# A change to a kernel

A Trainium2 kernel in raw Bass. Each change is traced through the code before it is run; then its result is given, and at the end why.

## The inputs

From the reference program:

~~~python
D_MODEL = 1024
BATCH = 1
SEQ = 256
DEPTH = 2
CONV_CH = D_MODEL // 2
CONV_WIDTH = 31
SB_HEADS = 8
SB_HEAD_DIM = 64
SB_WIDTH = SB_HEADS * SB_HEAD_DIM
Q_BLOCK = 128
EV_IN = 2 * CONV_CH + 3 * SB_WIDTH
EV_OUT_IN = CONV_CH + SB_WIDTH
LRU_WIDTH = D_MODEL
LRU_BLOCKS = 8
LRU_BLOCK_SIZE = LRU_WIDTH // LRU_BLOCKS
LRU_CONV_WIDTH = 4
LRU_C = 8.0
N_GROUPS = 4
EXPERTS_PER_GROUP = 4
N_EXPERTS = N_GROUPS * EXPERTS_PER_GROUP
TOP_K = 2
GROUP_SCORE_K = 2
D_FF_EXPERT = 512
MOE_BLOCK = 128
N_EVEN = (DEPTH + 1) // 2
N_ODD = DEPTH // 2
EPS = 1e-6
HEAD_DIM = 64
D_ATTN = 512
N_ATTN_HEADS = D_ATTN // HEAD_DIM
D_SGU = 512
N_SGU_GROUPS = 4
SGU_GROUP_DIM = D_SGU // N_SGU_GROUPS
CHUNK = 128
D_MIX = D_ATTN + D_SGU
D_IN = 3 * D_ATTN + 2 * D_SGU
D_FF = 2816
DILATED_PATTERNS = ((128, 1), (512, 4), (2048, 16))
ROPE_THETA = 500000.0
ROPE_DIM = HEAD_DIM // 4
NEG_INF = -1e30
_first_inputs = second_inputs
_narrow_inputs = second_inputs
_drawn_inputs = setup_inputs
def setup_inputs(seed=0):
    out = dict(first_inputs(seed))
    for name, value in second_inputs(seed + 1).items():
        if name != "x":
            out[name + "_2"] = value
    return out
def setup_inputs(seed=0):
    import zlib
    import numpy as np
    out = dict(_drawn_inputs(seed))
    spreads = {}
    factors = {'od_rg_b': 8.0, 'od_ig_b': 3.741}
    for name, (base, spread) in spreads.items():
        noise = np.random.default_rng([zlib.crc32(name.encode()), seed]).standard_normal(out[name].shape)
        drawn = base * np.exp(spread * noise) if base else spread * noise
        out[name] = __import__('jax').numpy.asarray(drawn.astype(out[name].dtype))
    for name, factor in factors.items():
        out[name] = (out[name] * factor).astype(out[name].dtype)
    return out
~~~

## The kernel

This version passes the check below. Parts that the changes do not touch are left out, as marked.

~~~python
from contextlib import ExitStack
import numpy as np
import concourse.bass as bass
from concourse import mybir
F32 = mybir.dt.float32
F32R = mybir.dt.float32r
ALU = mybir.AluOpType
ACT = mybir.ActivationFunctionType
X = mybir.AxisListType.X
T = 256
D = 1024
KC = D // 128
NE = 16
DFF = 2816
EPS = 1e-6
CAP = 128
# ... lines 17 to 22 stand in the diff
SHAPES = {
    "x": (1, T, D), "c": (1, D), "mod_w": (2, D, 6 * D), "mod_b": (2, 6 * D),
    "mix_norm_g": (2, D), "ffn_norm_g": (2, D), "ev_in_w": (1, D, 2560), "ev_dw_w": (1, 31, 512),
    "ev_dw_b": (1, 512), "ev_ln_g": (1, 512), "ev_ln_b": (1, 512), "ev_q_g": (1, 64), "ev_k_g": (1, 64),
    "ev_out_w": (1, D, D), "od_in_w": (1, D, 2 * D), "od_conv_w": (1, 4, D), "od_conv_b": (1, D),
    "od_rg_w": (1, 8, 128, 128), "od_rg_b": (1, D), "od_ig_w": (1, 8, 128, 128), "od_ig_b": (1, D),
    "od_lam": (1, D), "od_out_w": (1, D, D), "router_w": (D, NE), "router_b": (NE,),
    "ex_w1": (2, NE, D, 512), "ex_w3": (2, NE, D, 512), "ex_w2": (2, NE, 512, D),
    "norm_ffn1_2": (2, D), "ffn1_w_gate_2": (2, D, DFF), "ffn1_w_up_2": (2, D, DFF),
    "ffn1_w_down_2": (2, DFF, D), "norm_mix_2": (2, D), "w_in_2": (2, D, 2560),
    "sgu_ln_g_2": (2, 512), "sgu_ln_b_2": (2, 512), "sgu_w_2": (2, 4, 128, 128), "sgu_b_2": (2, 4, 128),
    "out_norm_attn_2": (2, 512), "out_norm_sgu_2": (2, 512), "w_out_2": (2, D, D),
    "norm_ffn2_2": (2, D), "ffn2_w_gate_2": (2, D, DFF), "ffn2_w_up_2": (2, D, DFF),
    "ffn2_w_down_2": (2, DFF, D), "final_norm_2": (D,),
}
def constants():
    p = np.arange(128)[:, None]
    f = np.arange(128)[None, :]
    out = {
        "ident": p == f,
        "ones": np.ones((128, 128)),
# ... lines 44 to 49 stand in the diff
    cnt, neg = [], []
    for th in range(2):
        q = th * 128 + p
        k = np.arange(T)[None, :]
        n = (np.abs(q - k) <= 64).astype(np.float32) + ((q - k) % 4 == 0) + ((q - k) % 16 == 0)
        cnt.append(n)
        neg.append(np.where(n > 0, 0.0, NEG))
    out["cnt"] = np.concatenate(cnt, 1)
    out["neg"] = np.concatenate(neg, 1)
    inv = np.float32(500000.0) ** (-np.arange(0, 16, 2, dtype=np.float32) / np.float32(16))
    ang = np.concatenate([(th * 128 + p).astype(np.float32) * inv[None, :] for th in range(2)], 1)
    out["cos"] = np.cos(ang.astype(np.float32))
    out["sin"] = np.sin(ang.astype(np.float32))
    i = np.arange(4)[:, None]
    j = np.arange(4)[None, :]
    out["first"] = np.broadcast_to((j < i).astype(np.float32).reshape(1, 16), (128, 16))
    out["eps"] = np.full((128, 1), EPS)
    return {n: np.ascontiguousarray(a, dtype=np.float32) for n, a in out.items()}
EVEN_MODS = ((0, 2), (0, 3), (0, 4), (0, 5), (1, 0), (1, 1))
ODD_MODS = ((1, 2), (1, 3), (1, 4), (1, 5))
def weight_plan():
    plan = []
    def by_cols(name, idx, rows, c0, n, split=True):
        kg = min(GRAN // n, rows // 128)
        for r in range(0, rows // 128, kg):
            plan.append(((name, idx, r * 128, c0), split, kg, n))
    def by_rows(name, idx, r0, k):
        kg = min(2, k)
# ... lines 78 to 80 left out
        for half in range(2):
            by_cols("mod_w", (l,), D, v * D + half * 512, 512, False)
    def square(name, idx, c0=0, n=2):
        for half in range(n):
# ... lines 85 to 121 left out
class Queue:
    def __init__(self, name, chained):
        self.name, self.chained = name, chained
        self.items, self.sem, self.n, self.last = [], None, 0, None
    def stage(self, sem):
        self.sem, self.n = sem, 0
    def add(self, fn, waits, signal=True, chain=None):
        waits = list(waits)
        if (self.chained if chain is None else chain) and self.last is not None:
            waits.append(self.last)
        tok = None
        if signal:
            self.n += 1
            tok = (self.sem, self.n)
            self.last = tok
        self.items.append((fn, waits, self.sem if signal else None, 1))
        return tok
    def enter(self, flag, tok, sem):
        self.items.append(("if", flag, [tok, self.last], None))
        self.kept = (self.sem, self.n, self.last)
        self.sem, self.n, self.last = sem, 0, None
    def leave(self):
        self.items.append((None, [self.last], None, 0))
        self.items.append(("end", None, None, None))
        self.sem, self.n, self.last = self.kept
    def add_dma(self, fn, waits, sem, value):
        self.items.append((fn, list(waits), sem, 16))
        return (sem, value)
    def emit(self, eng):
        self.run(eng, iter(self.items), {})
    def run(self, eng, items, seen):
        def wait(waits):
            for w in waits:
# ... lines 155 to 160 left out
        for item in items:
# ... lines 162 to 169 left out
            fn, waits, sem, inc = item
            wait(waits)
            if fn is None:
                continue
            ins = fn(eng)
            if sem is not None:
                ins.then_inc(sem, inc)
class Bank:
    def __init__(self, t):
# ... lines 179 to 185 stand in the diff
        base = [(nc.sbuf_base + 63) // 64 * 64]
        def sb(name, *shape, dt=F32, at=None):
            where = base[0] if at is None else at
            t = nc.alloc_sbuf_tensor_at(name, [128, *shape], dt, offset=where)
            if at is None:
                base[0] += (4 * int(np.prod(shape)) + 63) // 64 * 64
            return t
        def sem(name):
            return ctx.enter_context(nc.semaphore(name))
        PE, AC, VE, PO, SP = Queue("pe", False), Queue("act", True), Queue("dve", True), Queue("pool", True), Queue("sp", False)
        def stage(name):
            MARKS.append((name, PE.mm))
            for q in (PE, AC, VE, PO):
                q.stage(sem(f"s_{q.name}_{name}"))
        PE.mm = PE.inside = 0
        def pe(fn, *w, sig=False):
            PE.mm += PE.inside == 0
            return PE.add(fn, w, signal=sig)
# ... lines 204 to 207 left out
        def po(fn, *w):
            return PO.add(fn, w)
        def mm(o, lhsT, rhs, start, stop, *w, sig=False):
            return pe(lambda e: e.matmul(o, lhsT, rhs, start=start, stop=stop, skip_group_check=True), *w, sig=sig)
# ... lines 212 to 215 left out
        def tr(o, i, *w, sig=False):
            return pe(lambda e: e.transpose(o, i, ident), *w, sig=sig)
        def act(o, i, func, *w, **kw):
            return ac(lambda e: e.activation(o, i, func, **kw), *w)
        def tt(o, a, b, op, *w, chain=None):
            return ve(lambda e: e.tensor_tensor(o, a, b, op), *w, chain=chain)
        def ts(o, a, s1, s2, op0, op1, *w, chain=None):
            if s2 is None:
                return ve(lambda e: e.tensor_scalar(o, a, s1, None, op0), *w, chain=chain)
            return ve(lambda e: e.tensor_scalar(o, a, s1, s2, op0, op1), *w, chain=chain)
        def stt(o, a, s, b, op0, op1, *w, chain=None):
            return ve(lambda e: e.scalar_tensor_tensor(out=o, in0=a, scalar=s, in1=b, op0=op0, op1=op1), *w, chain=chain)
        def red(o, i, op, *w):
            return ve(lambda e: e.tensor_reduce(o, i, X, op), *w)
        def recip(o, i, *w):
            return ve(lambda e: e.reciprocal(o, i), *w)
        def vcopy(o, i, *w):
            return ve(lambda e: e.tensor_copy(o, i), *w)
        def bc(ap, n, axis=1):
            a = ap.unsqueeze(axis)
            shape = list(a.shape)
            shape[axis] = n
            return a.to_broadcast(shape)
        consts = {n: a.shape[1] for n, a in constants().items()}
        cst = sb("cst", sum(consts.values()))
        C, at = {}, 0
# ... lines 242 to 244 left out
        ident, ones = C["ident"], C["ones"]
        eps = C["eps"]
        xres = sb("xres", 2, D)
        hT = [sb(f"hT{i}", KC, T, dt=F32R) for i in "hl"]
        at = base[0]
# ... lines 250 to 254 left out
        rows = sb("rows", 4, 128)
        cols = sb("cols", 4, 128)
        crow = sb("crow", 128)
        identr = sb("identr", 128, dt=F32R)
# ... lines 259 to 263 left out
        small = sb("small", 512)
# ... lines 265 to 278 left out
        raws = [(sb(f"raw{i}", GRAN), sem(f"s_raw{i}")) for i in range(NRAW)]
        pairs = [[sb(f"pair{i}{n}", GRAN, dt=F32R) for n in "hl"] for i in range(NPAIR)]
        assert base[0] <= nc.sbuf_usable_end, base[0]
        banks = [Bank(ctx.enter_context(nc.psum_tensor(f"bank{i}", [128, 512], F32))) for i in range(8)]
        def region(at, *shape):
            n = int(np.prod(shape))
            a = arena[:, at:at + n]
            if len(shape) == 1:
                return a
            names = "abcd"[:len(shape)]
# ... lines 289 to 295 stand in the diff
                n = src.shape[0]
                AC.add_dma(lambda e, at=at, n=n, src=src: e.dma_start(rows[at:at + n, k, :], src), [], s_rows, 0)
                row_tile.n += 16
                at += n
            return at
        row_tile.n = 0
        def flat(name):
            a = A[name]
            k = len(a.shape)
            if k == 1:
                return a.rearrange("(k p) -> k p", p=128)
# ... lines 307 to 315 stand in the diff
                                       "norm_ffn1_2", "norm_mix_2", "sgu_b_2", "out_norm_attn_2")])
        n3 = row_tile(3, [flat(n) for n in ("out_norm_sgu_2", "norm_ffn2_2")])
        t_rows = (s_rows, row_tile.n)
        t_x = AC.add_dma(lambda e: e.dma_start(xres[:, :, :], A["x"].rearrange("a (t p) d -> p (a t) d", p=128)),
                         [], s_x, 16)
        nbc = 0
        for dst, src in ((qkg[:, 0, :], A["ev_q_g"][0, :]), (qkg[:, 1, :], A["ev_k_g"][0, :]),
                         (rb[:, :], A["router_b"])):
            AC.add_dma(lambda e, dst=dst, src=src: e.dma_start(dst, src.partition_broadcast(128)), [], s_bc, 0)
            nbc += 16
        AC.add_dma(lambda e: e.dma_start(rw[:, :, :], A["router_w"].rearrange("(k p) n -> p k n", p=128)),
                   [], s_bc, 0)
        t_bc = (s_bc, nbc + 16)
        plan = weight_plan()
        grans = [Granule() for _ in plan]
        at_raw, at_pair, at_take = [0], [0], [0]
        pair_of, raw_free = [], []
        def source(key):
            name, idx, r0, c0 = key
# ... lines 335 to 340 left out
        def issue():
# ... lines 342 to 349 left out
            key, split, k, n = plan[i]
# ... lines 351 to 354 left out
            else:
                name, idx, r0, c0 = key
# ... lines 357 to 371 left out
        def convert():
# ... lines 373 to 377 left out
            if m >= NPAIR:
                w = grans[splits[m - NPAIR]].free
                if w is None:
                    return False
            _, _, k, n = plan[i]
            t = raws[i % NRAW][0][:, 0:k * n]
            hi, lo = (p[:, 0:k * n] for p in pairs[m % NPAIR])
            a = ac(lambda e: e.activation(hi, t, ACT.Copy), grans[i].raw, *w)
            cut = int(k * n * share[0]) // 128 * 128
            v = [tt(lo[:, cut:], t[:, cut:], hi[:, cut:].bitcast(F32), ALU.subtract, a)]
            if cut:
                v.append(po(lambda e: e.tensor_tensor(lo[:, 0:cut], t[:, 0:cut], hi[:, 0:cut].bitcast(F32), ALU.subtract), a))
            grans[i].tok = v
            grans[i].views = [shape_of(p, k, n) for p in pairs[m % NPAIR]]
            raw_free[i] = v
            at_pair[0] += 1
            return True
# ... lines 395 to 402 stand in the diff
            g = grans[i]
            g.split, g.k, g.n = plan[i][1:]
            if not g.split:
                g.tok, g.views = [g.raw], [shape_of(raws[i % NRAW][0], g.k, g.n)]
            def release(tok):
                g.free = [tok]
                if not g.split:
# ... lines 410 to 419 stand in the diff
            i = turns.get(key, 0)
            turns[key] = i + 1
            return banks[among[i % len(among)]]
        def take(b):
            w, b.free = b.free, []
            return w
        def free(b, *toks):
            b.free = b.free + [t for t in toks if t is not None]
        def pair(t, *idx):
            return [x[idx] for x in t]
        def tok_major(src, name, idx, c0, bs, *waits, rows=D):
            ws = [take(b) for b in bs]
            K = rows // 128
            for r, g in weight(name, idx, rows, c0, 512):
                for th, b in enumerate(bs):
                    for c in range(g.k):
                        t = mm3(b.t[:, :], [x[:, r + c, th * 128:(th + 1) * 128] for x in src],
                                [x[:, c, :] for x in g.views], r + c == 0, r + c == K - 1,
                                *g.tok, *waits, *ws[th], sig=c == g.k - 1)
                    bs[th].done = t
                g.release(t)
            return [b.done for b in bs]
        def chan_major(src, name, idx, c0, n, bs, *waits):
            ws = [take(b) for b in bs]
            for r, g in weight(name, idx, D, c0, n):
                for f in range(n // 128):
                    o = bs[f // 2].t[:, (f % 2) * T:(f % 2 + 1) * T]
                    for c in range(g.k):
                        t = mm3(o, [x[:, c, f * 128:(f + 1) * 128] for x in g.views], [x[:, r + c, :] for x in src],
                                r + c == 0 and f % 2 == 0, r + c == KC - 1,
                                *g.tok, *waits, *ws[f // 2], sig=c == g.k - 1)
                    bs[f // 2].done = t
                g.release(t)
            return [b.done for b in bs]
        def split(dst, src, *w):
            a = act(dst[0], src, ACT.Copy, *w)
# ... lines 456 to 463 stand in the diff
            for th in range(2):
# ... lines 465 to 478 stand in the diff
                    a = act(hi, b.t[:, 0:T], ACT.Copy, t, *waits, *state.get("hT_free", []), scale=scale[:, c:c + 1])
                    e = stt(lo, b.t[:, 0:T], scale[:, c:c + 1], hi.bitcast(F32), ALU.mult, ALU.subtract, a)
                elif c % 2:
                    e = act(o, b.t[:, 0:T], ACT.Identity, t, *waits, scale=scale[:, c:c + 1], bias=shift[:, c:c + 1])
                else:
                    e = ts(o, b.t[:, 0:T], scale[:, c:c + 1], shift[:, c:c + 1], ALU.mult, ALU.add, t, *waits)
                    e0 = e
                free(b, e)
                if pairs and shift is not None and c % 4 == 3:
                    h4 = slice(c - 3, c + 1)
                    e = split(pair(hT, slice(None), h4), hf[:, h4, :], e, e0, *state.get("hT_free", []))
            state["arena"] = t
            state["hT"] = [e] if pairs else [e, e0]
# ... lines 492 to 505 stand in the diff
        c_dw = cols[:, 1, 0:124].rearrange("p (t k) -> p t k", k=4)
        c_dwb = cols[:, 1, 124:128]
        c2, at2 = {}, 0
        for n, w in (("ln_g", 4), ("ln_b", 4), ("cw", 32), ("cb", 8), ("rgb", 8), ("igb", 8), ("lam", 8),
                     ("ffn1", 16), ("mix", 16), ("sgub", 8), ("attn", 8)):
# ... lines 511 to 523 stand in the diff
                self.todo = [(l, v, half) for l, v in vectors for half in range(2)]
                self.bs, self.n, self.turns, self.tok = bs, 0, None, {}
            def turn(self):
                if self.turns is None:
                    return
                l, v, half, b, a, row, slot = self.turns
                self.turns = None
                for f in range(4):
                    t = pe(lambda e, f=f: e.transpose(b.t[:, f:f + 1], row[0:1, f * 128:(f + 1) * 128], ident[0:1, 0:1]),
# ... lines 533 to 535 left out
                o = modc[:, l, k, 4 * half:4 * half + 4]
                t = tt(o, b.t[:, 0:4], c_modb[:, l, v, 4 * half:4 * half + 4], ALU.add, t, t_cols)
# ... lines 538 to 543 left out
            def half(self):
                l, v, half = self.todo.pop(0)
# ... lines 546 to 574 left out
            def fill(self, n):
                for _ in range(min(n, len(self.todo))):
                    self.half()
            def finish(self):
                self.fill(99)
                self.turn()
        gn = [0, 0]
        def residual(name, idx, gate, *waits):
            done = []
            for nh in range(2):
                bs = [bank(4, 5, 6, 7) for _ in range(2)]
                tb = tok_major(catT, name, idx, nh * 512, bs, *waits)
                for th in range(2):
                    b, t = bs[th], tb[th]
                    o = xres[:, th, nh * 512:(nh + 1) * 512]
                    if gate is None:
                        t2 = tt(o, b.t[:, :], o, ALU.add, t)
                        free(b, t2)
                    else:
                        tmp = acc[:, th, nh * 512:(nh + 1) * 512]
                        t2 = tt(tmp, b.t[:, :], gate[:, nh * 512:(nh + 1) * 512], ALU.mult, t)
                        free(b, t2)
                        t2 = tt(o, o, tmp, ALU.add)
# ... lines 598 to 601 left out
        class Feed:
            def __init__(self):
                self.pending, self.n, self.last_u = None, 0, {}
            def down(self):
                w2, us, buf, nf, first, last, evac = self.pending
                self.pending = None
                name, idx, r0 = w2
# ... lines 609 to 623 left out
            def group(self, w1, w3, w2, c0, nf, first, last, evac):
# ... lines 625 to 629 left out
                t3 = chan_major(hT, *w3, c0, nf * 128, b3)
# ... lines 631 to 643 left out
            def finish(self):
                self.down()
        feed = Feed()
        def moe(l, k):
# ... lines 648 to 723 left out
            bA, bB, bC, bD = banks[0:4]
# ... lines 725 to 734 left out
            def gather(p, half, bs):
                g = G[p % 2]
                for i, b in enumerate(bs):
# ... lines 738 to 748 left out
                    a = act(hi, bv, ACT.Copy, t, *(state.get("hT_free", []) if p == 0 else []))
# ... lines 750 to 752 left out
            def turn_hot(e):
                b = bB
                w = take(b)
                g, gt = G[e // 2 % 2][:, :, e % 2 * CAP:(e % 2 + 1) * CAP], GT[e % 3]
                for th in range(2):
                    mm(b.t[0:CAP, 256:258], g[:, th, :], gr[:, th, e, :], th == 0, th == 1, t_gr, got["G", e // 2], *w)
                for th in range(2):
                    t = pe(lambda q, th=th: q.transpose(b.t[0:CAP, th * 128:(th + 1) * 128].bitcast(F32R), g[:, th, :],
                                                        identr[:, :]), *w, t_idr, sig=True)
                got["turned", e] = t
                a = act(gt[0:CAP, :, :].rearrange("p a b -> p (a b)"), b.t[0:CAP, 0:256], ACT.Copy, t,
                        got.get(("scattered", e - 3)))
# ... lines 765 to 773 stand in the diff
                    g.release(t)
                return t
            def turn_hidden(e):
                w = take(bA)
                uf = got["uf", e][0]
                for f in range(4):
                    t = pe(lambda q, f=f: q.transpose(bA.t[:, f * CAP:(f + 1) * CAP], uf[0:CAP, f * 128:(f + 1) * 128],
                                                      ident[0:CAP, 0:CAP]), *w, got["uf", e][1], sig=f == 3)
                hi, lo = (x[:, :, :].rearrange("p f c -> p (f c)") for x in ug)
                a = act(hi, bA.t[:, 0:4 * CAP], ACT.Copy, t, *(state["cat_free"] if e == 0 else []))
# ... lines 784 to 786 left out
            def down(e):
                ws = [take(bC), take(bD)]
# ... lines 789 to 804 left out
            def scatter(e):
                for i in range(4):
                    th, nh = i // 2, i % 2
                    b = banks[4 + i]
                    w = take(b) if e == 0 else []
                    gt = GT[e % 3][0:CAP, th, :]
                    for n in range(2):
                        t = mm(b.t[:, :], gt, yg[n][0:CAP, nh * 512:(nh + 1) * 512], e == 0 and n == 0, e == NE - 1 and n == 1,
# ... lines 813 to 815 left out
            one_hot(0)
            gather(0, 0, (bC, bD))
            gather(0, 1, (bA, bB))
            turn_hot(0)
            for e in range(NE):
# ... lines 821 to 833 stand in the diff
                if e + 1 < NE:
                    turn_hot(e + 1)
                if e:
                    scatter(e - 1)
                down(e)
            scatter(NE - 1)
            state["hT_free"] = [t3]
            state["cat_free"] = [got["scattered", NE - 1]]
            for i in range(4):
                th, nh = i // 2, i % 2
                b = banks[4 + i]
                o, x = acc[:, th, nh * 512:(nh + 1) * 512], xres[:, th, nh * 512:(nh + 1) * 512]
# ... lines 846 to 853 left out
        def overflow(l, gate_row, late, t_flag):
            f1 = flag[0:1, 0:1]
            s_w = [sem(f"s_over_w{l}{i}") for i in range(4)]
            PE.inside = 1
            for q in (PE, AC, VE):
                q.enter(f1, t_flag, sem(f"s_over_{q.name}{l}"))
# ... lines 860 to 915 left out
        mods = Mods(((0, 0), (0, 1)), (banks[0], banks[1]))
# ... lines 917 to 941 left out
        def taps():
            for k in range(31):
                for c in range(4):
                    if k == 0:
                        cur[c] = ts(u[:, c, :], upad[:, c, 0:T], c_dw[:, 0, c:c + 1], c_dwb[:, c:c + 1], ALU.mult, ALU.add,
                                    t_u, t_pad, t_cols, chain=False)
# ... lines 948 to 955 left out
        mods = Mods(EVEN_MODS, (banks[6], banks[7]))
        conv(5)
        tq = {}
        for n, (name, dst) in enumerate((("q", qs), ("k", ks), ("v", vs))):
            bs = [bank(0, 1, 2, 3) for _ in range(2)]
# ... lines 961 to 1051 left out
        for ch in range(4):
# ... lines 1053 to 1055 left out
            c0 = (ch % 2) * T
# ... lines 1057 to 1064 left out
            if ch % 2:
# ... lines 1066 to 1068 left out
                t_o = tt(lo, bv, hi.bitcast(F32), ALU.subtract, a)
# ... lines 1070 to 1102 left out
        if stop not in ("even", "moe0"):
# ... lines 1104 to 1127 left out
            for half in range(2):
                bs = [bank(4, 5, 6, 7) for _ in range(2)]
# ... lines 1130 to 1147 left out
            for half in range(2):
                bs = [bank(4, 5, 6, 7) for _ in range(2)]
                tb = chan_major(hT, "od_in_w", (0,), half * 512, 512, bs)
                for i, b in enumerate(bs):
                    ch = half * 4 + 2 * i
# ... lines 1153 to 1155 left out
            mods = Mods(ODD_MODS, (banks[6], banks[7]))
            txc = [split(pair(catT, slice(None), slice(4 * i, 4 * i + 4)), xc[:, 4 * i:4 * i + 4, :], cur[4 * i + 3],
                         *state["cat_free"]) for i in range(2)]
            g = take_weight("gates")
            for ch in range(8):
                for n, (dst, bias) in enumerate(((rr, "rgb"), (ii, "igb"))):
                    b = bank(0, 1, 2, 3)
                    t = mm3(b.t[:, 0:T], [x[:, 8 * n + ch, :] for x in g.views], [x[:, ch, :] for x in catT], True, True,
                            *g.tok, txc[ch // 4], *take(b), sig=True)
                    a = act(dst[:, ch, :], b.t[:, 0:T], ACT.Sigmoid, t, bias=c2[bias][:, ch:ch + 1])
# ... lines 1166 to 1175 stand in the diff
                ts(xb8[:, h4, :], tn[:, h4, :], 1.0, None, ALU.add, None, t_a)
# ... lines 1177 to 1182 stand in the diff
                    ve(lambda e, ch=ch: e.tensor_tensor_scan(tn[:, ch, :], rr[:, ch, :], ii[:, ch, :], 0.0, ALU.mult, ALU.add))
# ... lines 1184 to 1189 stand in the diff
        if stop not in ("even", "moe0", "odd"):
            moe(1, 1)
        def mixer2(l):
            u_ = region(0, 2, 512)
            g_ = region(1024, 2, 512)
# ... lines 1195 to 1199 left out
            Px = region(7168, 4, 512)
            PT = region(9216, 4, 512)
            o_ = region(11264, 2, 512)
            lng, lnb = acc[:, 0, 0:512], acc[:, 0, 512:1024]
            wsT = acc[:, 1, 0:512].rearrange("p (g t) -> p g t", g=4)
            wsr = acc[:, 1, 512:1024].rearrange("p (g t) -> p g t", g=4)
            s_l = sem(f"s_sgu{l}")
            wx = [*state["x"], state["arena"]]
            AC.add_dma(lambda e: e.dma_start(lng, A["sgu_ln_g_2"][l, :].partition_broadcast(128)), wx, s_l, 0)
            AC.add_dma(lambda e: e.dma_start(lnb, A["sgu_ln_b_2"][l, :].partition_broadcast(128)), wx, s_l, 0)
            AC.add_dma(lambda e: e.dma_start(wsr, A["sgu_w_2"][l].rearrange("g t s -> t g s")), wx, s_l, 0)
            t_l = (s_l, 48)
# ... lines 1212 to 1218 stand in the diff
                    free(bs[th], tq[n, th])
                state["hT_free"] = [tb[1]]
            proj(0, q, ACT.Copy)
            proj(1, k, ACT.Copy)
            proj(2, v, ACT.Copy)
            b = bank(4, 5, 6, 7)
            w = take(b)
            for g in range(4):
                t = tr(b.t[:, g * 128:(g + 1) * 128], wsr[:, g, :], t_l, *w, sig=True)
            t_ws = act(wsT, b.t[:, :].rearrange("p (g t) -> p g t", g=4), ACT.Copy, t)
            free(b, t_ws)
            cs = [bc(C[n].rearrange("p (t f) -> p t f", t=2), 8, 2) for n in ("cos", "sin")]
            tT = {}
            for n, dst, dT in ((0, q, qT), (1, k, kT)):
# ... lines 1233 to 1241 left out
                for pr in range(2):
                    b = bank(0, 1, 2, 3)
                    w = take(b)
                    for a2 in range(2):
                        for th in range(2):
                            c = pr * 2 + a2
                            tp = tr(b.t[:, a2 * T + th * 128:a2 * T + (th + 1) * 128],
                                    dst[:, th, c * 128:(c + 1) * 128], t, *w, sig=True)
                    tp = act(dT[:, pr * 2:pr * 2 + 2, :], b.t[:, :].rearrange("p (a n) -> p a n", a=2), ACT.Copy, tp)
                    free(b, tp)
            t_qk = tp
            nm, den = small[:, 64:80], small[:, 80:96]
            jobs = [(th, par, j) for th in range(2) for par in range(2) for j in range(2)]
            tz = {}
# ... lines 1256 to 1262 stand in the diff
                           m == 0, m == 1, t_qk, *w, sig=m == 1)
                tz[n] = (b, t)
            tp_ = {}
            def soft(n):
                th, par, j = jobs[n]
                b, t = tz[n]
                P = Px[:, n % 4, :].rearrange("p (m k) -> p m k", m=2)
                neg = bc(C["neg"][:, th * T:(th + 1) * T], 2)
                cnt = bc(C["cnt"][:, th * T:(th + 1) * T], 2)
                t = stt(P, b.t[:, :].rearrange("p (m k) -> p m k", m=2), 0.125, neg, ALU.mult, ALU.add, t, tt4.get(n % 4))
# ... lines 1273 to 1275 left out
                for m in range(2):
                    t = act(P[:, m, :], P[:, m, :], ACT.Exp, t, bias=nn[:, m:m + 1])
                tp_[n] = (t, P, cnt)
            def weigh(n):
                t, P, cnt = tp_[n]
                t = tt(P, P, cnt, ALU.mult, t)
                red(den[:, 2 * n:2 * n + 2], P, ALU.add)
# ... lines 1283 to 1288 stand in the diff
                w = take(b)
                P = Px[:, n % 4, :]
                for i in range(4):
                    t = tr(b.t[:, i * 128:(i + 1) * 128], P[:, i * 128:(i + 1) * 128], tp_[n], *w, sig=True)
                tt4[n % 4] = t
                t = act(PT[:, n % 4, :], b.t[:, :], ACT.Copy, t, tpv.get(n % 4))
# ... lines 1295 to 1298 left out
            def pv(n):
                th, par, j = jobs[n]
                b = ob[th]
                w = take(b) if firsts[th] else []
                for m in range(2):
                    h = 2 * (2 * j + m) + par
                    for kb in range(2):
                        i = m * 2 + kb
                        t = mm(b.t[:, h * 64:(h + 1) * 64], PT[:, n % 4, i * 128:(i + 1) * 128], v[:, kb, h * 64:(h + 1) * 64],
                               firsts[th], kb == 1, tpt[n], tq[2, 1], *w, sig=i == 3)
# ... lines 1309 to 1323 stand in the diff
            turnP(7)
            pv(6)
            pv(7)
            t_den = recip(den, den)
            for th in range(2):
                for par in range(2):
                    o4 = o_[:, th, :].rearrange("p (c two d) -> p c two d", two=2, d=64)[:, :, par, :]
                    b4 = ob[th].t[:, :].rearrange("p (c two d) -> p c two d", two=2, d=64)[:, :, par, :]
                    dd = den[:, 8 * th + 4 * par:8 * th + 4 * par + 4]
# ... lines 1333 to 1369 stand in the diff
                b = bank(0, 1, 2, 3)
                w = take(b)
                cc = c % 4
                for th in range(2):
                    tp = tr(b.t[:, th * 128:(th + 1) * 128], src[:, th, cc * 128:(cc + 1) * 128], t, *w,
                            sig=th == 1)
                g = col[:, l * 4 + cc:l * 4 + cc + 1]
                hi, lo = pair(catT, slice(None), c)
                a = act(hi, b.t[:, 0:T], ACT.Copy, tp, *state["cat_free"], scale=g)
                e = stt(lo, b.t[:, 0:T], g, hi.bitcast(F32), ALU.mult, ALU.subtract, a)
# ... lines 1380 to 1383 left out
        if stop is None or stop not in order:
            c_f1 = c2["ffn1"].rearrange("p (l k) -> p l k", l=2)
# ... lines 1386 to 1404 left out
        s_out, s_fin = sem("s_out"), sem("s_fin")
        dst = out.rearrange("a (t p) d -> p (a t) d", p=128)
        if stop is not None:
            SP.add_dma(lambda e: e.dma_start(dst, xres[:, :, :]), state["x"], s_out, 16)
            SP.items.append((None, [(s_out, 16)], None, 0))
        else:
            fin = region(0, D)
            td = AC.add_dma(lambda e: e.dma_start(fin, A["final_norm_2"].partition_broadcast(128)),
                            [state["arena"]], s_fin, 16)
            xn = region(12288, 2, D)
# ... lines 1415 to 1423 stand in the diff
        @block.sync
        def _(eng):
            SP.emit(eng)
        @block.gpsimd
        def _(eng):
            PO.emit(eng)
        @block.scalar
        def _(eng):
            AC.emit(eng)
        @block.vector
        def _(eng):
            VE.emit(eng)
        @block.tensor
        def _(eng):
            PE.emit(eng)
def build(nc, stop=None):
    A = {}
    for n, shape in SHAPES.items():
        A[n] = nc.dram_tensor(f"in_{n}", shape, F32, kind="ExternalInput").ap()
    k = constants()
    width = sum(a.shape[1] for a in k.values())
    A["constants"] = nc.dram_tensor("in_constants", (128, width), F32, kind="ExternalInput").ap()
# ... lines 1446 to 1456 left out
~~~

## The check

Each version is built for the chip and then run in the instruction-level simulator with its race detector on. The run must end, and the outputs must be finite and agree with the reference within bounds. A version can fail by a data race, a semaphore race, a deadlock, NaN or inf, wrong values, a read of memory that it has not written, or a refusal by the build. The simulator fills memory that was never written with NaN and refuses most reads of bytes that still belong to an earlier tile.

## Change 1, to the kernel above

~~~diff
--- before.py
+++ after.py
@@ -17,6 +17,7 @@
 NRAW = 3
 MARKS = []
 SHARE = 0.25
+MIX_AT = (1, 3, 5, 7)
 NPAIR = 3
 GRAN = 2048
 NEG = -1e30
@@ -44,6 +45,7 @@
         "ntri": -(p >= f).astype(np.float32),
         "nones": -np.ones((128, 128)),
         "below": p < f,
+        "minushalf": np.full((128, 16), -0.5),
         "iota": np.broadcast_to(f, (128, 128)),
         "negdiag": np.where(p < f, 0.0, NEG),
     }
@@ -179,7 +181,7 @@
         self.t, self.free = t, []
 class Granule:
     def __init__(self):
-        self.free = None
+        self.free = self.raw = self.tok = None
 def program(nc, A, out, stop=None):
     ctx = ExitStack()
     with ctx:
@@ -289,7 +291,11 @@
             return a.rearrange(f"p ({' '.join(names)}) -> p {' '.join(names)}", **dict(zip(names, shape)))
         s_cst, s_x, s_rows, s_bc = sem("s_cst"), sem("s_x"), sem("s_rows"), sem("s_bc")
         s_g = [sem("s_g0"), sem("s_g1")]
-        t_cst = AC.add_dma(lambda e: e.dma_start(cst[:, :], A["constants"]), [], s_cst, 16)
+        crow8 = crow[0:8, :]
+        s_c = sem("s_c")
+        t_c0 = AC.add_dma(lambda e: e.dma_start(crow8, A["c"].rearrange("a (k p) -> (a k) p", p=128)), [], s_c, 16)
+        t_id = AC.add_dma(lambda e: e.dma_start(cst[:, 0:128], A["constants"][:, 0:128]), [], s_c, 32)
+        t_cst = AC.add_dma(lambda e: e.dma_start(cst[:, 128:], A["constants"][:, 128:]), [], s_cst, 16)
         def row_tile(k, parts):
             at = 0
             for src in parts:
@@ -307,9 +313,6 @@
             if k == 2:
                 return a.rearrange("a (k p) -> (a k) p", p=128)
             return a.rearrange("a b (k p) -> (a b k) p", p=128)
-        crow8 = crow[0:8, :]
-        AC.add_dma(lambda e: e.dma_start(crow8, flat("c")), [], s_rows, 0)
-        row_tile.n += 16
         row_tile(0, [flat(n) for n in ("mix_norm_g", "ffn_norm_g", "mod_b")])
         row_tile(1, [flat(n) for n in ("ev_dw_w", "ev_dw_b")])
         row_tile(2, [flat(n) for n in ("ev_ln_g", "ev_ln_b", "od_conv_w", "od_conv_b", "od_rg_b", "od_ig_b", "od_lam",
@@ -395,8 +398,9 @@
         def advance():
             while issue() or convert():
                 pass
-        def take_weight(*key):
-            advance()
+        def take_weight(*key, ahead=True):
+            if ahead or grans[at_take[0]].raw is None or (plan[at_take[0]][1] and grans[at_take[0]].tok is None):
+                advance()
             i = at_take[0]
             assert plan[i][0] == key, (plan[i][0], key)
             at_take[0] += 1
@@ -410,10 +414,10 @@
                     raw_free[i] = [tok]
             g.release = release
             return g
-        def weight(name, idx, rows, c0, n):
+        def weight(name, idx, rows, c0, n, hold=False):
             kg = min(GRAN // n, rows // 128)
             for r in range(0, rows // 128, kg):
-                yield r, take_weight(name, idx, r * 128, c0)
+                yield r, take_weight(name, idx, r * 128, c0, ahead=not (hold and r + kg == rows // 128))
         turns = {}
         def bank(*among):
             key = among
@@ -456,8 +460,9 @@
             return tt(dst[1], src, dst[0].bitcast(F32), ALU.subtract, a)
         state = {"x": [t_x, t_x], "hT": None, "cat": []}
         def rstd(at, n, of, *w):
-            a = act(small[:, at:at + n], small[:, at:at + n], ACT.Sqrt, *w, scale=1.0 / of, bias=eps)
-            return recip(small[:, at + n:at + 2 * n], small[:, at:at + n], a)
+            t = ts(small[:, at:at + n], small[:, at:at + n], 1.0 / of, EPS, ALU.mult, ALU.add, *w)
+            return po(lambda e: e.tensor_tensor(small[:, at + n:at + 2 * n], small[:, at:at + n], C["minushalf"][:, 0:n],
+                                                ALU.pow), t, t_cst)
         def norm_T(scale, shift, *waits, pairs=True):
             xn = region(12288, 2, D)
             tl = []
@@ -465,14 +470,17 @@
                 tl.append(act(xn[:, th, :], xres[:, th, :], ACT.Square, *state["x"], state["arena"],
                               accum_out=small[:, th:th + 1]))
             r = rstd(0, 2, D, tl[-1])
-            ts_ = [ts(xn[:, 0, :], xres[:, 0, :], small[:, 2:3], None, ALU.mult, None, r),
-                   act(xn[:, 1, :], xres[:, 1, :], ACT.Copy, r, scale=small[:, 3:4])]
+            ts_ = {}
+            for half in range(2):
+                h5 = slice(512 * half, 512 * half + 512)
+                ts_[0, half] = ts(xn[:, 0, h5], xres[:, 0, h5], small[:, 2:3], None, ALU.mult, None, r)
+                ts_[1, half] = act(xn[:, 1, h5], xres[:, 1, h5], ACT.Copy, r, scale=small[:, 3:4])
             hf = region(10240, KC, T)
             for c in range(KC):
                 b = bank(0, 1, 2, 3)
                 w = take(b)
                 for th in range(2):
-                    t = tr(b.t[:, th * 128:(th + 1) * 128], xn[:, th, c * 128:(c + 1) * 128], *w, ts_[th], sig=th == 1)
+                    t = tr(b.t[:, th * 128:(th + 1) * 128], xn[:, th, c * 128:(c + 1) * 128], *w, ts_[th, c // 4], sig=th == 1)
                 o = hf[:, c, :]
                 if shift is None:
                     hi, lo = pair(hT, slice(None), c)
@@ -492,14 +500,6 @@
             return [e]
         stage("pre")
         state["arena"] = None
-        t_cols = []
-        for k in range(4):
-            n = (128, 128, 120, n3)[k]
-            b = bank(0, 1, 2, 3)
-            t = pe(lambda e, b=b, k=k, n=n: e.transpose(b.t[:, 0:n], rows[0:n, k, :], ident[0:n, 0:n]),
-                   t_rows, t_cst, *take(b), sig=True)
-            t_cols = vcopy(cols[:, k, 0:n], b.t[:, 0:n], t)
-            free(b, t_cols)
         c_mix = cols[:, 0, 0:16].rearrange("p (l k) -> p l k", l=2)
         c_ffn = cols[:, 0, 16:32].rearrange("p (l k) -> p l k", l=2)
         c_modb = cols[:, 0, 32:128].rearrange("p (l v k) -> p l v k", l=2, v=6)
@@ -511,13 +511,21 @@
             c2[n] = cols[:, 2, at2:at2 + w]
             at2 += w
         c2["sgu"], c2["ffn2"] = cols[:, 3, 0:8], cols[:, 3, 8:24]
-        t_idr = vcopy(identr[:, :], ident, t_cst)
-        t = act(crow8, crow8, ACT.Silu, t_rows)
+        t_idr = vcopy(identr[:, :], ident, t_id)
+        t = act(crow8, crow8, ACT.Silu, t_id)
         b = bank(0, 1, 2, 3)
-        t = pe(lambda e, b=b: e.transpose(b.t[:, 0:8], crow8, ident[0:8, 0:8]), t, *take(b), sig=True)
+        t = pe(lambda e, b=b: e.transpose(b.t[:, 0:8], crow8, ident[0:8, 0:8]), t, t_id, *take(b), sig=True)
         t_cond = vcopy(condT[:, :], b.t[:, 0:8], t)
         free(b, t_cond)
         t_cbc = vcopy(cbc[:, :, :], bc(condT[:, :], 128, 2), t_cond)
+        t_cols = []
+        for k in range(4):
+            n = (128, 128, 120, n3)[k]
+            b = bank(0, 1, 2, 3)
+            t = pe(lambda e, b=b, k=k, n=n: e.transpose(b.t[:, 0:n], rows[0:n, k, :], ident[0:n, 0:n]),
+                   t_rows, t_cst, *take(b), sig=True)
+            t_cols = vcopy(cols[:, k, 0:n], b.t[:, 0:n], t)
+            free(b, t_cols)
         mrow = acc[:, 0, :].rearrange("p (a n) -> p a n", a=2)
         class Mods:
             def __init__(self, vectors, bs):
@@ -765,9 +773,9 @@
                 v = red(gg[0:CAP, e:e + 1], b.t[0:CAP, 256:258], ALU.add, a)
                 free(b, v)
                 got["GT", e], got["gg", e] = a, v
-            def rows_times(name, e, b, *waits):
+            def rows_times(name, e, b, *waits, hold=False):
                 w = take(b)
-                for r, g in weight(name, (l, e), D, 0, 512):
+                for r, g in weight(name, (l, e), D, 0, 512, hold):
                     for c in range(g.k):
                         t = mm3(b.t[0:CAP, :], [x[:, r + c, e % 2 * CAP:(e % 2 + 1) * CAP] for x in xg[e // 2 % 2]], [x[:, c, :] for x in g.views],
                                 r + c == 0, r + c == KC - 1, *g.tok, *waits, *w, sig=c == g.k - 1)
@@ -821,13 +829,14 @@
                 if e % 2 == 0 and e + 2 < NE:
                     one_hot(e // 2 + 1)
                 t1 = rows_times("ex_w1", e, bA, got["x", e // 2])
-                t3 = rows_times("ex_w3", e, bB)
+                t3 = rows_times("ex_w3", e, bB, hold=True)
                 uf = region(13056, 512)
                 a = act(uf[0:CAP, :], bA.t[0:CAP, :], ACT.Silu, t1, t3)
                 free(bA, a)
                 v = tt(uf[0:CAP, :], uf[0:CAP, :], bB.t[0:CAP, :], ALU.mult, a, t3)
                 free(bB, v)
                 got["uf", e] = (uf, v)
+                advance()
                 if e // 2 + 1 < NE // 2:
                     gather(e // 2 + 1, e % 2, (bC, bD))
                 turn_hidden(e)
@@ -1166,10 +1175,11 @@
                     free(b, a)
             g.release(t)
             t_xc = t
-            mods.finish()
+            mods.fill(2)
             for half in range(2):
                 h4 = slice(half * 4, half * 4 + 4)
                 t = tt(rr[:, h4, :], rr[:, h4, :], bc(c8[:, h4], T, 2), ALU.mult, a, t_c8)
+                mods.fill(1)
                 act(tn[:, h4, :], rr[:, h4, :], ACT.Tanh, t, scale=-1.0)
                 t_a = act(rr[:, h4, :], rr[:, h4, :], ACT.Exp)
                 xb8 = xb[:, :, 0:T]
@@ -1177,6 +1187,7 @@
                 recip(xb8[:, h4, :], xb8[:, h4, :])
                 t = tt(tn[:, h4, :], tn[:, h4, :], xb8[:, h4, :], ALU.mult)
                 t_s = act(tn[:, h4, :], tn[:, h4, :], ACT.Sqrt, t, scale=2.0)
+                mods.fill(1)
                 tt(ii[:, h4, :], ii[:, h4, :], xc[:, h4, :], ALU.mult)
                 tt(ii[:, h4, :], ii[:, h4, :], tn[:, h4, :], ALU.mult, t_s)
                 for ch in range(half * 4, half * 4 + 4):
@@ -1184,6 +1195,7 @@
                 t = tt(gy[:, h4, :], gy[:, h4, :], tn[:, h4, :], ALU.mult)
                 t = split(pair(catT, slice(None), h4), gy[:, h4, :], t, t_xc)
             state["arena"] = t
+            mods.finish()
             residual("od_out_w", (0,), gbc[:, 0, :], t, mods.tok[1, 2])
             norm_T(modc[:, 1, 3, :], modc[:, 1, 2, :], pairs=False)
             stage("moe1")
@@ -1212,7 +1224,7 @@
             tq = {}
             small_at = 64
             def proj(n, dst, func):
-                bs = [bank(4, 5, 6, 7) for _ in range(2)]
+                bs = [bank(2, 3) for _ in range(2)]
                 tb = tok_major(hT, "w_in_2", (l,), n * 512, bs, *state["hT"])
                 for th in range(2):
                     tq[n, th] = act(dst[:, th, :], bs[th].t[:, :], func, tb[th], state["arena"])
@@ -1256,7 +1268,7 @@
             def scores(n):
                 th, par, j = jobs[n]
                 r = slice(64 * par, 64 * par + 64)
-                b = bank(0, 1, 2, 3)
+                b = bank(0, 1)
                 w = take(b)
                 for m in range(2):
                     t = mm(b.t[:, m * T:(m + 1) * T], qT[r, 2 * j + m, th * 128:(th + 1) * 128], kT[r, 2 * j + m, :],
@@ -1283,6 +1295,32 @@
                 tp_[n] = t
             tt4 = {}
             tpt = {}
+            sq2 = region(11264, 2, 512)
+            def norm_g():
+                red(small[:, 96:98], g_, ALU.add, tq[4, 1])
+                ts(small[:, 96:98], small[:, 96:98], -1.0 / 512, None, ALU.mult, None)
+                for th in range(2):
+                    t = ts(g_[:, th, :], g_[:, th, :], small[:, 96 + th:97 + th], None, ALU.add, None)
+                for th in range(2):
+                    t = act(sq2[:, th, :], g_[:, th, :], ACT.Square, t, accum_out=small[:, 100 + th:101 + th])
+                t = rstd(100, 2, 512, t)
+                for th in range(2):
+                    ts(g_[:, th, :], g_[:, th, :], small[:, 102 + th:103 + th], None, ALU.mult, None, t)
+                tt(g_, g_, bc(lng, 2), ALU.mult, t_l)
+                return tt(g_, g_, bc(lnb, 2), ALU.add)
+            def spatial(t_g):
+                for th in range(2):
+                    b = bank(2, 3)
+                    w = take(b)
+                    for g in range(4):
+                        t = mm(b.t[:, g * 128:(g + 1) * 128], wsT[:, g, :], g_[:, th, g * 128:(g + 1) * 128], g == 0, g == 3,
+                               t_g, t_ws, *w, sig=g == 3)
+                    for g in range(4):
+                        s_ = slice(g * 128, (g + 1) * 128)
+                        t2 = stt(u_[:, th, s_], b.t[:, s_], c2["sgub"][:, l * 4 + g:l * 4 + g + 1], u_[:, th, s_],
+                                 ALU.add, ALU.mult, t)
+                    free(b, t2)
+                return t2
             ob = [banks[4], banks[5]]
             def turnP(n):
                 b = bank(6, 7)
@@ -1309,15 +1347,23 @@
                         firsts[th] = False
                 tpv[n % 4] = t
                 tpv[th, "all"] = t
-            for n in range(4):
+            for n in range(2):
                 scores(n)
             for n in range(8):
+                if n == MIX_AT[0]:
+                    proj(3, u_, ACT.Gelu)
+                if n == MIX_AT[1]:
+                    proj(4, g_, ACT.Gelu)
+                if n == MIX_AT[2]:
+                    t_g = norm_g()
+                if n == MIX_AT[3]:
+                    t2 = spatial(t_g)
                 soft(n)
                 if n >= 1:
                     weigh(n - 1)
                     turnP(n - 1)
-                    if n - 1 + 4 < 8:
-                        scores(n - 1 + 4)
+                if n + 2 < 8:
+                    scores(n + 2)
                 if n >= 2:
                     pv(n - 2)
             weigh(7)
@@ -1333,37 +1379,12 @@
                     t = tt(o4, b4, bc(dd, 64, 2), ALU.mult, t_den, tpv[th, "all"])
                 free(ob[th], t)
             t_o = t
-            proj(3, u_, ACT.Gelu)
-            proj(4, g_, ACT.Gelu)
-            red(small[:, 96:98], g_, ALU.add, tq[4, 1])
-            ts(small[:, 96:98], small[:, 96:98], -1.0 / 512, None, ALU.mult, None)
             for th in range(2):
-                t = ts(g_[:, th, :], g_[:, th, :], small[:, 96 + th:97 + th], None, ALU.add, None)
-            for th in range(2):
-                t = act(Px[:, th, :], g_[:, th, :], ACT.Square, t, tt4[3], tt4[2], tt4[1], tt4[0],
-                        accum_out=small[:, 100 + th:101 + th])
-            t = rstd(100, 2, 512, t)
-            for th in range(2):
-                ts(g_[:, th, :], g_[:, th, :], small[:, 102 + th:103 + th], None, ALU.mult, None)
-            tt(g_, g_, bc(lng, 2), ALU.mult, t_l)
-            t_g = tt(g_, g_, bc(lnb, 2), ALU.add)
-            for th in range(2):
-                b = bank(4, 5, 6, 7)
-                w = take(b)
-                for g in range(4):
-                    t = mm(b.t[:, g * 128:(g + 1) * 128], wsT[:, g, :], g_[:, th, g * 128:(g + 1) * 128], g == 0, g == 3,
-                           t_g, t_ws, *w, sig=g == 3)
-                for g in range(4):
-                    s_ = slice(g * 128, (g + 1) * 128)
-                    t2 = stt(u_[:, th, s_], b.t[:, s_], c2["sgub"][:, l * 4 + g:l * 4 + g + 1], u_[:, th, s_],
-                             ALU.add, ALU.mult, t)
-                free(b, t2)
-            for th in range(2):
-                act(Px[:, th, :], o_[:, th, :], ACT.Square, t_o, accum_out=small[:, 104 + th:105 + th])
+                act(Px[:, th, :], o_[:, th, :], ACT.Square, t_o, *tt4.values(), accum_out=small[:, 104 + th:105 + th])
                 t = act(Px[:, 2 + th, :], u_[:, th, :], ACT.Square, t2, accum_out=small[:, 106 + th:107 + th])
             t = rstd(104, 4, 512, t)
             for th in range(2):
-                ts(o_[:, th, :], o_[:, th, :], small[:, 108 + th:109 + th], None, ALU.mult, None)
+                ts(o_[:, th, :], o_[:, th, :], small[:, 108 + th:109 + th], None, ALU.mult, None, t)
                 t = ts(u_[:, th, :], u_[:, th, :], small[:, 110 + th:111 + th], None, ALU.mult, None)
             for c in range(8):
                 src, col = (o_, c2["attn"]) if c < 4 else (u_, c2["sgu"])
@@ -1415,9 +1436,9 @@
             for th in range(2):
                 t = act(xn[:, th, :], xres[:, th, :], ACT.Square, *state["x"], state["arena"],
                         accum_out=small[:, th:th + 1])
-            t = rstd(0, 2, D, t)
+            r = rstd(0, 2, D, t)
             for th in range(2):
-                t = stt(xn[:, th, :], xres[:, th, :], small[:, 2 + th:3 + th], fin, ALU.mult, ALU.mult, td)
+                t = stt(xn[:, th, :], xres[:, th, :], small[:, 2 + th:3 + th], fin, ALU.mult, ALU.mult, r, td)
                 SP.add_dma(lambda e, th=th: e.dma_start(dst[:, th, :], xn[:, th, :]), [t], s_out, 16)
             SP.items.append((None, [(s_out, 32)], None, 0))
         block = ctx.enter_context(nc.Block())
~~~

### Trace

1. The hunks, in order.
 - `MIX_AT` is added. `"minushalf"` (16 columns) joins the constants, before `iota`. `Granule` starts with `raw` and `tok` as None.
 - The DMAs of `c`, the first 128 columns and the rest of the constants are split over `s_c` and `s_cst`. The `crow8` load leaves `s_rows`.
 - `take_weight` and `weight` gain `ahead`/`hold`.
 - `rstd` becomes a VE `ts` and a Pool `pow`.
 - `norm_T` scales in two column halves.
 - The `t_cols` block moves behind `t_cbc`; `identr` and Silu wait `t_id`.
 - `rows_times` gains `hold`; an `advance()` follows the gated product.
 - In the odd mixer `mods.finish()` becomes `fill(2)`, four `fill(1)`, and a late `finish()`.
 - In `mixer2`, `proj` uses banks 2,3; `scores` banks 0,1; `norm_g` and `spatial` run inside the attention loop with scratch `sq2`; the old tail goes.
 - The final norm waits on `r`.

2. Constants. Width grows by 16 fp32, 64 bytes per partition; the total cannot be formed and the growth is small. `consts` takes widths from `constants()`, and `build` sizes the DRAM tensor from the same dict. `ident` is the first key, so columns 0:128 should be it; the lines that fill `C` are left out.

3. Semaphores of the load. `s_c` receives 16 from `crow8` and 16 from the identity. Can a wait at 16 be met by a mixture of both? The Trainium skill's DMA page warns that an intermediate value does not tell which bytes landed. The token `t_c0` (16) is never waited on; Silu, `identr` and the first transpose wait `t_id` = 32, which needs both DMAs whole. `s_rows` loses one DMA, and `row_tile.n += 16` for it goes too, so `t_rows` still equals the full sum. Closed.

4. Who still waits for the constants? The `t_cols` transposes read `ident` with only `t_rows, t_cst`, but PE already waited `t_id` at the `crow8` transpose earlier in its stream. VE formerly met `t_cst` in `identr`; now the `t_cols` copies wait on PE, which waited `t_cst`, so later VE reads of `cos`, `neg` and `cnt` are ordered. Pool waits `t_cst` in `rstd` by itself. The four `t_cols` copies precede any mod use through `t_cols`. Banks rotate 0 then 1,2,3,0, each with `take`/`free`. Closed.

5. `rstd`. VE writes `small[at:at+n]` and the token `t` goes to Pool, which writes `small[at+n:at+2n]`. Operands are SBUF fp32, legal for GpSimd; the Trainium skill does not list `pow`. Scaled mean square plus EPS is positive, so power -0.5 is finite. The old `recip` ran on chained VE, so VE readers needed no wait. Now each needs the Pool token:
 - `norm_T`: all four scalings pass `r`.
 - `norm_g`: both `ts` pass `t`.
 - mixer tail: `ts(o_...)` at th=0 passes `t`; the `u_` scaling follows on the same chained queue, and th=1 follows again.
 - final: `stt(..., r, td)`.
 Any call in left-out lines cannot be checked, including whether its n stays within 16 and whether its readers wait.

6. `rstd` write-after-read. `norm_T`'s ACT reads `small[:, 3:4]`. The next Square is later on the chained ACT queue, VE waits for it, and Pool waits for VE. Pool's read of `small[0:2]` precedes ACT's next `accum_out` because ACT waited `r`. Closed.

7. `norm_T` halves. Chunk c covers columns 128c; c=0 and 3 lie in 0:512, c=4 and 7 in 512:1024. `ts_[th, c // 4]` matches. The Square output in `xn` is overwritten by VE only after `r`, which follows both Squares.

8. Weights. With `kg = 4`, `ex_w3` takes r=0 (ahead) and r=4 (held). If the held granule is not loaded or converted, `raw is None` or `tok is None` calls `advance()`. Could the delay deadlock? Waits name only tokens already created, and queues are appended in the same program order, so a dependency always points backwards. Take order against `plan` is unchanged. Closed.

9. Odd mixer. Four vectors give 8 halves: 2, then 4 singles, then `finish` takes the rest and turns the last row. No other weight is taken between, so plan order holds. `residual` and the following `norm_T` come after `finish`. The `modc` adds are on VE before `ts_`, PE waits for `ts_`, and ACT waits for PE. Banks 6,7 are not used by others in that span; gates used 0 to 3. Mods' row sits in `acc`; `tn`, `xb`, `rr` and `ii` have left-out definitions, so an overlap with `acc` cannot be excluded from the print.

10. `mixer2` banks. `scores(0)` and `scores(1)` take 0,1. At n=0, `soft(0)` reads its bank, then `scores(2)` takes bank 0. At n=5, `scores(7)` takes bank 1 after `soft(5)`. In total 2+6 = 8. This needs `soft` to free its bank before `scores(n+2)`; those lines are left out, but `weigh` shows no `free` and the only printed read of that bank is the `stt` in `soft`, so the free plausibly sits there. `proj` at n=1 and n=3 uses 2,3 with `free(bs[th], tq[n, th])`; `spatial` at n=7 takes them after. `ob` holds 4,5 while `turnP` uses 6,7; no loop user rotates over 4 to 7. Closed as far as printed.

11. `mixer2` arena. `u_` is 0 to 1024 and `g_` 1024 to 2048. The five left-out lines have exactly 5120 words for `q`, `k`, `v` (1024 each) and `qT`, `kT` (1024 each) before `Px` at 7168. So writing `u_` and `g_` during attention fits without overlap.

12. `sq2` is the very range of `o_`, 11264 to 12288. Does it destroy attention output? `o_` is first printed as written after `t_den`, past the loop, while `norm_g` runs at n=5. ACT writes `sq2`; the `ts` in `rstd` waits for it on VE; the `o_` writes come later on chained VE. Ordered, and nothing reads `sq2` later. `PT` ends at 11264, so PV is not touched.

13. Order of the moved work. `norm_g` waits `tq[4, 1]`, with th=0 earlier on chained ACT. `spatial` waits `t_g, t_ws`, and its `stt` follows `u_`'s Gelu: the VE wait on `tq[4,1]` covers the earlier `tq[3,*]`. `hT` remains until `hT_free`, set by the last `proj`. `small[96:104]` is clear of `den` at 80:96.

14. Tail. Squares into `Px` wait `t_o` and all `tt4` tokens; after n=7 every slot has one. VE's `red` on `P` precedes `t_o`. The `u_` squares wait `t2`, the last `stt`. Slots 2 and 3 are covered by ACT order after the first. Closed.

15. Weighing. No printed line breaks an order. The riskiest new access is the reader of the Pool-written `small`, closed by the `t`/`r` waits of step 5; next is `sq2` over `o_`, closed by the VE wait in `rstd`. What remains is left-out `rstd` callers and the `pow` operand, either of which could yield a race or a refusal. The forecast is a pass.

Verdict before the run: it passes the check (chance of passing: 82 in 100).

### Result

The version passed the check.

## Why change 1 passed

A near version failed with a data race:

~~~text
PsumBankConflict: PSUM bank conflict (core 0): DVE READ(bank2) and the earlier PE WRITE(bank2) both use PSUM bank 2, partitions 0-31, and nothing orders them: the earlier instruction is PE instruction #6325 and engine DVE is only synchronized with PE instructions through #6301.
Prior Instruction I-20787 :  PE Matmult out=[dt.float32@bank2_set:[[512, 128], [1, 512]]] in=[dt.float32r@pair1h_89_set+1536:[[2048, 128], [1, 512]], dt.float32r@hTl_52_set+1920:[[2048, 128], [1, 128]]] start_tensor_calc=False stop_tensor_calc=True tile_size=(128, 128) tile_position=(0, 0)  update:S[s_pe_mix0]++1
[cut]
~~~

From that version to this one:

~~~diff
--- before.py
+++ after.py
@@ -1225,5 +1225,5 @@
             small_at = 64
             def proj(n, dst, func):
-                bs = [bank(0, 1, 2, 3) for _ in range(2)]
+                bs = [bank(2, 3) for _ in range(2)]
                 tb = tok_major(hT, "w_in_2", (l,), n * 512, bs, *state["hT"])
                 for th in range(2):
@@ -1269,5 +1269,5 @@
                 th, par, j = jobs[n]
                 r = slice(64 * par, 64 * par + 64)
-                b = bank(0, 1, 2, 3)
+                b = bank(0, 1)
                 w = take(b)
                 for m in range(2):
@@ -1311,5 +1311,5 @@
             def spatial(t_g):
                 for th in range(2):
-                    b = bank(0, 1, 2, 3)
+                    b = bank(2, 3)
                     w = take(b)
                     for g in range(4):
@@ -1348,5 +1348,5 @@
                 tpv[n % 4] = t
                 tpv[th, "all"] = t
-            for n in range(4):
+            for n in range(2):
                 scores(n)
             for n in range(8):
@@ -1363,6 +1363,6 @@
                     weigh(n - 1)
                     turnP(n - 1)
-                    if n - 1 + 4 < 8:
-                        scores(n - 1 + 4)
+                if n + 2 < 8:
+                    scores(n + 2)
                 if n >= 2:
                     pv(n - 2)
@@ -1437,7 +1437,7 @@
                 t = act(xn[:, th, :], xres[:, th, :], ACT.Square, *state["x"], state["arena"],
                         accum_out=small[:, th:th + 1])
-            t = rstd(0, 2, D, t)
+            r = rstd(0, 2, D, t)
             for th in range(2):
-                t = stt(xn[:, th, :], xres[:, th, :], small[:, 2 + th:3 + th], fin, ALU.mult, ALU.mult, td)
+                t = stt(xn[:, th, :], xres[:, th, :], small[:, 2 + th:3 + th], fin, ALU.mult, ALU.mult, r, td)
                 SP.add_dma(lambda e, th=th: e.dma_start(dst[:, th, :], xn[:, th, :]), [t], s_out, 16)
             SP.items.append((None, [(s_out, 32)], None, 0))
~~~

The easiest place to break is the PSUM bank choice in `mixer2`, because `proj(3, ...)` now runs while scores wait to be read. `bank` only rotates; `take` returns `b.free` and empties it. A bank whose reader has not yet been queued therefore gives an empty wait list.

In the near version, `scores(0)` to `scores(3)` fill four consecutive banks of `bank(0, 1, 2, 3)`. At n=1 only `soft(0)` has been queued, so `proj` takes the bank of `scores(0)` and then that of `scores(1)`, which is still unread. The message fits: the `hTl` offset 1920 is 7*256+128, so th=1, chunk 7, the second `proj` bank, named bank2. The DVE read, likely `soft(1)`, is ordered only through PE #6301, while PE #6325 wrote later.

The passing version uses `bank(2, 3)` for `proj` and `bank(0, 1)` for `scores`. It starts with two scores and queues `scores(n + 2)` after `soft(n)`, so a score bank returns only after its reader is queued. The same diff also mends a second fault, which the message does not report: in the near version the final `stt` read the `small` that Pool writes and waited only for `td`, and now it also waits for `r`. The deciding rule, that a rotated bank must already have its reader in `free`, comes from the code; the message shows the conflict. The Trainium skill says that PSUM must be guarded by bank and quadrant, and that a collision raises an error.

The trace in hindsight. The forecast was right. Step 10 decided it, following banks 0,1 through `scores(2)` and `scores(7)` and keeping `proj` on 2,3. The trace did not say that `take` gives no wait for an unread bank, and step 15 ranked `small` and `sq2` as riskiest rather than the banks. Steps 2, 5, 9, 10 and 11 rested partly on left-out lines: `C`, other `rstd` callers, the odd mixer's buffers, the `free` in `soft` and the arena regions. The pass settles these doubts in the simulator and shows that the build accepts the Pool `pow`; no run on a chip is shown.

To carry over. When work that takes rotating PSUM banks is moved inside a loop that keeps results pending, count the banks whose readers are not yet queued, since here `take` returns no wait for them. Give the new user separate banks, or queue each reader before its bank comes round again.
